# Two-layer latent and context block with four branches and routed experts

A Trainium2 kernel in raw Bass, and a series of changes to it. Each change is traced through the code, then its result is given.

Each layer runs as stages on the Pool, tensor, scalar and vector queues, and `leave()` separates the stages with a drain and a wait on `stage`. The sync queue streams weight blocks into `ring`, which has four slots; `ring_in` reports a landed block and `ring_used` a consumed one. In the expert stage eight trips of two experts run: Pool loads `pair` and copies `xg`, the vector queue builds `put`, and the tensor queue writes gate and up products to `ps` banks 0 to 3, turns the hidden rows through banks 4 and 7, and writes the down projection to banks 5 and 6. ACT copies that into `ysb`, combining matmuls scatter it into banks `c % 4`, and the vector queue adds each bank into `acc`. The semaphores `e_put`, `e_hid`, `e_y`, `e_comb` and `e_acc` order these steps, and `at` adds the counts of earlier layers.

## The inputs

The reference program's inputs, by name, type and shape:

~~~text
x: float32 [1, 512, 1024]
c: float32 [1, 1024]
ctx: float32 [1, 256, 1024]
c_ctx: float32 [1024]
w_mod: float32 [2, 1024, 6144]
b_mod: float32 [2, 6144]
w_in: float32 [2, 1024, 5392]
attn_sink: float32 [2, 8]
na_rpb: float32 [2, 8, 15, 31]
conv_w: float32 [2, 31, 512]
conv_b: float32 [2, 512]
conv_ln_g: float32 [2, 512]
conv_ln_b: float32 [2, 512]
mlstm_gate_b: float32 [2, 16]
w_branch: float32 [2, 4, 512, 1024]
w_gate: float32 [2, 1024, 4096]
b_gate: float32 [2, 4096]
w_out: float32 [2, 1024, 1024]
ln1_g: float32 [2, 1024]
ln1_b: float32 [2, 1024]
w_router: float32 [2, 1024, 16]
w_exp_gate: float32 [2, 16, 1024, 1024]
w_exp_up: float32 [2, 16, 1024, 1024]
w_exp_down: float32 [2, 16, 1024, 1024]
ln2_g: float32 [2, 1024]
ln2_b: float32 [2, 1024]
~~~

## The kernel

This version passes the check below. Parts that the changes do not touch are left out, as marked.

~~~python
import concourse.bass as bass
from concourse import mybir
from contextlib import ExitStack, contextmanager
import numpy as np
P = 128
D = 1024
KD = D // P
DEPTH = 2
LAT, CTX = 512, 256
TOK = LAT + CTX
TL, TC = LAT // P, CTX // P
NT = TL + TC
GRID_W = 64
HD = 64
HEADS = 8
MH = 4
MU = 2 * MH
KS = 31
HALO = KS // 2
BW = 512
FB = BW // P
NBR = 4
E = 16
CAPL, CAPC = 2 * LAT // E, 2 * CTX // E
CAP = CAPL + CAPC
EPS = 1e-6
NEG = -1e30
ALPHA = float((2.0 * DEPTH) ** 0.25)
QSCALE = float(HD ** -0.5)
MSCALE = float(P ** -0.5)
RING = 4
NCH = 512
DROWS = 16
LSEG, CSEG = LAT + 2 * HALO, CTX + 2 * HALO
WORK = 16500
MV = P + 1
MOD_BLOCKS = 6 * D // NCH
IN_BLOCKS = 11
B_IN = MOD_BLOCKS
B_MERGE = B_IN + IN_BLOCKS
B_OUT = B_MERGE + 2 * 2 * NBR
B_EXP = B_OUT + 2
LAYER_BLOCKS = B_EXP + 6 * E
LAYER_SIGNALS = """
conv_part merge_part out_part mod_bias_in params_in mod_row mod_out xhat x_in0 x_in1 conv_zero rope_in
bias_in0 bias_in1 a_rcp a_scaled a_max rows1_in x1_in router_in slots slots_out rows2_in acc_zero e_put
pair_in xg x2 x_out mod_cols h_done xhat_T conv_glu ab_out rope_done rope_rot conv_sum conv_sq conv_sumsq
a_exp a_scores a_probT a_turned a_out a_values d_out m_cum m_diag m_rows m_scores m_arg m_keys m_weights m_num
m_mm m_kw m_state m_outer o_sig o_mm o_gated o_out o_turned z_part p_y xn h2_done xn_T r_logits r_aff r_affT
r_slotT g_out g_mm e_acc e_hid e_turned e_hidT e_y e_comb var std conv_sig conv_cent conv_var conv_std
conv_normed m_abs m_log m_exps m_arg2 m_gate m_carried z_gate p_var p_std r_cent r_exp e_sil q_var q_std
ab_part d_part
""".split()
def tiles_out(l):
    return NT if l < DEPTH - 1 else TL
def units(l):
    return [(kind, h, n) for kind in "AB" for h in range(HEADS) for n in range(tiles_out(l))]
def local_keys(kind, n):
    if n >= TL:
        return 0, 0
    if kind == "B":
        return 0, LAT
    return max(n - 1, 0) * P, min(n + 2, TL) * P
class Chain:
    def __init__(self, eng, sem):
        self.eng, self.sem, self.n, self.at = eng, sem, 0, None
    def __call__(self, ins):
        self.n += 1
        ins.then_inc(self.sem, 1)
    def wait(self, lag=0):
        self.eng.wait_ge(self.sem, self.n - lag if self.at is None else self.at + self.n - lag)
class Signal:
    turns = 1
    def __init__(self, sem):
        self.sem, self.before, self.now = sem, 0, 0
    def by(self, k):
        self.now += k * Signal.turns
        return self.sem, k
    def at(self, v):
        return self.sem, v + self.before
    def next_layer(self):
        self.before, self.now = self.before + self.now, 0
@contextmanager
def turns(eng, n):
    Signal.turns = n
    with eng.Fori(0, n) as i:
        yield i
    Signal.turns = 1
class Parts:
    def __init__(self, sem, ring_used, layer, order, count):
        self.signal, self.place, n = sem, {}, 0
        self.ring_used, self.first = ring_used, layer * LAYER_BLOCKS
        for b, j in order:
            last = j == (count[b] if isinstance(count, dict) else count) - 1
            n += not last
            self.place[b, j] = None if last else n
    def by(self, b, j):
        return (self.ring_used, 1) if self.place[b, j] is None else self.signal.by(1)
    def of(self, b, j):
        n = self.place[b, j]
        return (self.ring_used, self.first + b + 1) if n is None else self.signal.at(n)
def build(nc, A, out):
    f32 = mybir.dt.float32
    ALU = mybir.AluOpType
    ACT = mybir.ActivationFunctionType
    AX = mybir.AxisListType.X
    ctx = ExitStack()
    with ctx:
        def sb(name, shape):
            return ctx.enter_context(nc.sbuf_tensor(name, shape, f32))
        sems = {n: Signal(ctx.enter_context(nc.semaphore(n))) for n in LAYER_SIGNALS}
        for n in ("stage_done", "ring_used", "const_in", "silu", "act_own", "dve_own",
                  *(f"ring_in{i}" for i in range(RING))):
            sems[n] = ctx.enter_context(nc.semaphore(n))
        def S(name, l=None):
            assert (name in LAYER_SIGNALS) == (l is not None), name
            return sems[name]
        mod_d = nc.dram_tensor("mod_d", (DEPTH, 2, 6 * D), f32, kind="Internal").ap()
        x_d = nc.dram_tensor("x_d", (NT, P, D), f32, kind="Internal").ap()
        slot_d = nc.dram_tensor("slot_d", (DEPTH, 2, E, TOK), f32, kind="Internal").ap()
# ... lines 121 to 132 left out
        ps = ctx.enter_context(nc.psum_tensor("ps", [P, 8, 512], f32))
# ... lines 134 to 138 left out
        def cut(t, at, *shape):
            n = int(np.prod(shape))
            assert at + n <= t.shape[1], (at, n, t.shape)
            v = t[:, at:at + n]
            if len(shape) == 2:
                v = v.rearrange("p (a b) -> p a b", a=shape[0])
            if len(shape) == 3:
                v = v.rearrange("p (a b c) -> p a b c", a=shape[0], b=shape[1])
            return v, at + n
# ... lines 148 to 223 left out
        def conv_parts(l):
            order = [(B_IN + b, j) for j in range(FB) for b in range(2)]
            return Parts(S("conv_part", l), ring_used, l, order, FB)
        def ab_groups(l):
            g = [(2, j, FB, "f", "qA") for j in range(FB)]
            g += [(3, j, 2 + NT, "f", "kA") for j in range(2)] + [(3, 2 + t, 2 + NT, "t", "vA") for t in range(NT)]
            g += [(4, j, FB, "f", "qB") for j in range(FB)] + [(5, j, FB, "f", "kB") for j in range(FB)]
            return g + [(6, t, NT, "t", "vB") for t in range(NT)]
        def d_groups(l):
            g = [(7, j, FB, "f", "qD") for j in range(FB)] + [(8, j, FB, "f", "kD") for j in range(FB)]
            return g + [(9, t, NT, "t", "vD") for t in range(NT)]
        def group_parts(name, l, groups):
            return Parts(S(name, l), ring_used, l, [(B_IN + g[0], g[1]) for g in groups],
                         {B_IN + g[0]: g[2] for g in groups})
        def merge_parts(l):
            order = [(B_MERGE + 2 * i + b, j) for i in range(2 * NBR) for j in range(FB) for b in range(2)]
            return Parts(S("merge_part", l), ring_used, l, order, FB)
        def out_parts(l):
            order = [(B_OUT + half, t) for t in range(tiles_out(l)) for half in range(2)]
            return Parts(S("out_part", l), ring_used, l, order, tiles_out(l))
        block = ctx.enter_context(nc.Block())
        class Stages:
            def __init__(self, eng):
                self.eng, self.k = eng, 0
            def leave(self):
                self.eng.drain().then_inc(stage, 1)
                self.k += 1
                self.eng.wait_ge(stage, 4 * self.k)
        state = {}
        def layer(l):
# ... lines 254 to 256 left out
                def load(src, k=KD):
                    nonlocal n
                    if n >= RING:
                        sp.wait_ge(ring_used, n + 1 - RING)
                    sp.dma_start(ring[:, n % RING, 0:k, :], src).then_inc(ring_in[n % RING], 16)
                    n += 1
                def cols(w, c):
                    return w[:, c:c + NCH].rearrange("(k p) n -> p k n", p=P)
# ... lines 265 to 286 left out
            def _(pool):
                st = state.setdefault("pool", Stages(pool))
                load = nc.gpsimd.dma_start
                def x_tile(l, t):
                    if l:
                        return x_d[t]
                    return A["x"][0, t * P:(t + 1) * P, :] if t < TL else A["ctx"][0, (t - TL) * P:(t - TL + 1) * P, :]
# ... lines 294 to 300 left out
                load(mgate_b[:, :, :], A["b_gate"][l]).then_inc(*S("params_in", l).by(16))
                pool.wait_ge(*S("mod_row", l).at(MOD_BLOCKS))
                load(mod_d[l], mod_row[0:2, :]).then_inc(*S("mod_out", l).by(16))
                pool.wait_ge(*S("mod_out", l).at(16))
                pool.wait_ge(*S("params_in", l).at(64))
                st.leave()
                for t in range(NT):
                    if t >= 2:
                        pool.wait_ge(*S("xhat", l).at(t - 1))
                    load(xin[:, t % 2, :], x_tile(l, t)).then_inc(*S(f"x_in{t % 2}", l).by(16))
                st.leave()
                nc.gpsimd.memset(cpad, 0.0).then_inc(*S("conv_zero", l).by(1))
                load(rope_t, A["rope"][:, 0:2 * LAT].rearrange("p (a n) -> p a n", a=2)).then_inc(*S("rope_in", l).by(16))
                load(rot, A["rope"][:, 2 * LAT:2 * LAT + P]).then_inc(*S("rope_in", l).by(16))
                st.leave()
                st.leave()
                pool.wait_ge(*S("rope_in", l).at(32))
                st.leave()
                def load_bias(h):
                    load(bias[:, h % 2, :], A["bias"][l, :, h, :]).then_inc(*S(f"bias_in{h % 2}", l).by(16))
                load_bias(0)
                load_bias(1)
                for u, (kind, h, n) in enumerate(units(l)):
                    lo, hi = local_keys(kind, n)
                    nk = hi - lo + CTX
                    pool.wait_ge(*S("a_rcp", l).at(u + 1))
                    nc.gpsimd.tensor_scalar(prob[:, u % 3, 0:nk], prob[:, u % 3, 0:nk], soft[:, u % 4, 6:7],
                                            None, ALU.mult).then_inc(*S("a_scaled", l).by(1))
                    if kind == "B" and n == 0 and 1 <= h < HEADS - 1:
                        pool.wait_ge(*S("a_max", l).at(u))
                        load_bias(h + 1)
                st.leave()
                for _ in range(4):
                    st.leave()
                for v, src in enumerate((mod_d[l, 0:1, 2 * D:3 * D], mod_d[l, 1:2, 2 * D:3 * D],
                                         A["ln1_g"][l:l + 1, :], A["ln1_b"][l:l + 1, :])):
                    load(rows1[:, v, :], src.to_broadcast([P, D])).then_inc(*S("rows1_in", l).by(16))
                for t in range(full):
                    load(x1[:, t, :], x_tile(l, t)).then_inc(*S("x1_in", l).by(16))
                pool.wait_ge(*S("rows1_in", l).at(64))
                pool.wait_ge(*S("x1_in", l).at(16 * full))
                st.leave()
                load(wr, A["w_router"][l].rearrange("(k p) e -> p k e", p=P)).then_inc(*S("router_in", l).by(16))
                pool.wait_ge(*S("slots", l).at(1))
                for v, row in enumerate((slotR, affR)):
                    load(slot_d[l, v, :, 0:full * P], row[0:E, 0:full * P]).then_inc(*S("slots_out", l).by(16))
                pool.wait_ge(*S("slots_out", l).at(32))
                pool.wait_ge(*S("router_in", l).at(16))
                st.leave()
                st.leave()
                for v, src in enumerate((mod_d[l, 0:1, 5 * D:6 * D], mod_d[l, 1:2, 5 * D:6 * D],
                                         A["ln2_g"][l:l + 1, :], A["ln2_b"][l:l + 1, :])):
                    load(rows2[:, v, :], src.to_broadcast([P, D])).then_inc(*S("rows2_in", l).by(16))
                nc.gpsimd.memset(acc, 0.0).then_inc(*S("acc_zero", l).by(1))
                with turns(pool, E // 2) as i:
                    for j in range(2):
                        e = i * 2 + j
                        pool.wait_ge(*S("e_put", l).at(i * 2 + j))
                        for v in range(2):
                            load(pair[0:CAPL, v, 0:LAT], slot_d[l, v, bass.ds(e, 1), 0:LAT].to_broadcast([CAPL, LAT])
                                 ).then_inc(*S("pair_in", l).by(16))
                            if full == NT:
                                load(pair[CAPL:CAP, v, LAT:TOK],
                                     slot_d[l, v, bass.ds(e, 1), LAT:TOK].to_broadcast([CAPC, CTX])
                                     ).then_inc(*S("pair_in", l).by(16))
                        pool.wait_ge(ring_used, i * 12 + (l * LAYER_BLOCKS + B_EXP + 6 * j - 2))
                        for s, src in enumerate((xgA, xgB)):
                            nc.gpsimd.tensor_copy(xg[:, s * 4:s * 4 + 4, :],
                                                  src[:, :, bass.ds(e, 1), :].rearrange("p k a c -> p k (a c)")
                                                  ).then_inc(*S("xg", l).by(1))
                pool.wait_ge(*S("rows2_in", l).at(64))
                st.leave()
                for t in range(full):
                    pool.wait_ge(*S("x2", l).at(t + 1))
                    dst = x_d[t] if l < DEPTH - 1 else out[0, t * P:(t + 1) * P, :]
                    load(dst, x1[:, t, :]).then_inc(*S("x_out", l).by(16))
                pool.wait_ge(*S("x_out", l).at(16 * full))
                st.leave()
            @block.tensor
            def _(pe):
                st = state.setdefault("pe", Stages(pe))
                mm = nc.tensor.matmul
                n = l * LAYER_BLOCKS
                if l == 0:
                    pe.wait_ge(S("const_in"), 48)
                    pe.wait_ge(S("silu"), 1)
                def take():
                    nonlocal n
                    pe.wait_ge(ring_in[n % RING], 16 * (n // RING + 1))
                    n += 1
                    return (n - 1) % RING
                def feature_major(bank, slot, c, kb, src, toks):
                    for a, b, bk in toks:
                        for k in range(kb):
                            last = mm(ps[:, bank + bk, 0:b - a], ring[:, slot, k, c:c + P], src[:, k, a:b],
                                      start=k == 0, stop=k == kb - 1)
                    return last
                def token_major(dst, slot, c0, c1, src, t, kb=KD):
                    for k in range(kb):
                        last = mm(dst, src[:, k, t * P:(t + 1) * P], ring[:, slot, k, c0:c1], start=k == 0, stop=k == kb - 1)
                    return last
                full = tiles_out(l)
                even = [(0, TOK // 2, 0), (TOK // 2, TOK, 1)]
                some = even if full == NT else [(0, LAT, 0)]
# ... lines 405 to 587 left out
                    if t < full:
                        if t >= 2:
                            pe.wait_ge(*S("p_y", l).at(t - 1))
                        for half in range(2):
                            token_major(ps[:, 2 * (t % 2) + half, :], slots[half], 0, NCH, zT, t
                                        ).then_inc(*op.by(B_OUT + half, t))
                    if t:
                        pe.wait_ge(*S("xn", l).at(t))
                        if t >= 3:
                            pe.wait_ge(*S("h2_done", l).at(t - 2))
                        for k in range(KD):
                            o = 2 * D + (t - 1) % 2 * D + k * P
                            last = nc.tensor.transpose(psf[:, o:o + P], xn[:, (t - 1) * D + k * P:(t - 1) * D + (k + 1) * P], ident)
                        last.then_inc(*S("xn_T", l).by(1))
                st.leave()
                pe.wait_ge(*S("router_in", l).at(16))
                for t in range(full):
                    for k in range(KD):
                        last = mm(ps[:, 0, t * E:(t + 1) * E], h_v[:, k, t * P:(t + 1) * P], wr[:, k, :],
                                  start=k == 0, stop=k == KD - 1)
                last.then_inc(*S("r_logits", l).by(1))
                pe.wait_ge(*S("r_aff", l).at(1))
                for t in range(full):
                    last = nc.tensor.transpose(psf[0:E, 2 * 512 + t * P:2 * 512 + (t + 1) * P], aff[:, t, :], ident)
                last.then_inc(*S("r_affT", l).by(1))
                pe.wait_ge(*S("slots", l).at(1))
                for t in range(full):
                    last = nc.tensor.transpose(ps[:, 4, t * E:(t + 1) * E], slotR[0:E, t * P:(t + 1) * P], ident[0:E, 0:E])
                last.then_inc(*S("r_slotT", l).by(1))
                st.leave()
                g = 0
                for k in range(KD):
                    for part in range(3 if full == NT else 2):
                        if g >= 4:
                            pe.wait_ge(*S("g_out", l).at(g - 3))
                        ts = range(TL) if part < 2 else range(TC)
                        for t in ts:
                            tok = (t if part < 2 else TL + t) * D + k * P
                            rhs = pick_l[:, t, 8 * part:8 * part + 8, :] if part < 2 else pick_c[:, t, :, :]
                            last = mm(ps[:, g % 4, :], xn[:, tok:tok + P], rhs, start=t == 0, stop=t == ts[-1])
                        last.then_inc(*S("g_mm", l).by(1))
                        g += 1
                st.leave()
                m = CAP if full == NT else CAPL
                ncomb = 2 * full
                n0 = n
                with turns(pe, E // 2) as i:
                    for j in range(2):
                        def ready(b):
                            q = n0 + 6 * j + b
                            pe.wait_ge(ring_in[q % RING], i * (16 * 12 // RING) + 16 * (q // RING + 1))
                            return q % RING
                        pe.wait_ge(*S("xg", l).at(i * 4 + 2 * j + 2))
                        pe.wait_ge(*S("e_acc", l).at(i * 2 * ncomb + ncomb * j))
                        for b in range(4):
                            s = ready(b)
                            for k in range(KD):
                                last = mm(ps[0:m, b, :], xg[:, k, 0:m], ring[:, s, k, :], start=k == 0, stop=k == KD - 1)
                            last.then_inc(ring_used, 1)
                        for half in range(2):
                            pe.wait_ge(*S("e_hid", l).at(i * 4 + 2 * j + half + 1))
                            for b in range(4):
                                k = 4 * half + b
                                dst, src = ps[:, 4 + 3 * half, b * CAP:b * CAP + m], hid[0:m, k * P:(k + 1) * P]
                                if b == 0:
                                    mm(dst, src, ident[0:m, 0:m], start=True, stop=True)
                                else:
                                    last = nc.tensor.transpose(dst, src, ident[0:m, 0:m])
                            last.then_inc(*S("e_turned", l).by(1))
                        pe.wait_ge(*S("e_hidT", l).at(i * 4 + 2 * j + 2))
                        for b in range(2):
                            s = ready(4 + b)
                            for k in range(KD):
                                last = mm(ps[0:m, 5 + b, :], hidT[:, k, 0:m], ring[:, s, k, :], start=k == 0, stop=k == KD - 1)
                            last.then_inc(ring_used, 1)
                        pe.wait_ge(*S("e_put", l).at(i * 2 + j + 1))
                        for b in range(2):
                            pe.wait_ge(*S("e_y", l).at(i * 4 + 2 * j + b + 1))
                            for t in range(full):
                                c = b * full + t
                                if c >= 4:
                                    pe.wait_ge(*S("e_acc", l).at(i * 2 * ncomb + (ncomb * j + c - 3)))
                                r = slice(0, CAPL) if t < TL else slice(CAPL, CAP)
                                mm(ps[:, c % 4, :], put[r, t * P:(t + 1) * P], ysb[r, b * NCH:(b + 1) * NCH],
                                   start=True, stop=True).then_inc(*S("e_comb", l).by(1))
                n += 6 * E
                st.leave()
                st.leave()
            @block.scalar
            def _(act):
                st = state.setdefault("act", Stages(act))
                fn = nc.scalar.activation
                own = state.setdefault("act_own", Chain(act, S("act_own")))
                if l == 0:
                    act.wait_ge(S("const_in"), 48)
                    fn(s2T[:, :, :], s2T[:, :, :], ACT.Silu).then_inc(S("silu"), 1)
                full = tiles_out(l)
                ctx_out = full == NT
                def even(v):
                    return v.rearrange("p (a n) -> p a n", a=2)
                st.leave()
                def modulate(t, base, v, done):
                    s = 0 if t < TL else 1
                    for k in range(KD):
                        last = fn(h_v[:, k, t * P:(t + 1) * P], psf[:, base + k * P:base + (k + 1) * P], ACT.Identity,
                                  bias=modc[:, v, k, s:s + 1], scale=modc[:, v + 1, k, s:s + 1])
                    last.then_inc(*done.by(1))
                for t in range(NT + 1):
                    if t < NT:
                        act.wait_ge(*S("var", l).at(t + 1))
                        fn(stat[:, t % 2, 15:16], stat[:, t % 2, 14:15], ACT.Sqrt).then_inc(*S("std", l).by(1))
                    if t:
                        act.wait_ge(*S("xhat_T", l).at(t))
                        modulate(t - 1, (t - 1) % 2 * D, 0, S("h_done", l))
                st.leave()
                pa = conv_parts(l)
                for j in range(FB):
                    act.wait_ge(*pa.of(B_IN + 1, j))
                    if j >= 1:
                        act.wait_ge(*S("conv_glu", l).at(j))
                    b = 4 * (j % 2) + 2
                    last = fn(csg[:, 0:LAT], ps[:, b, :], ACT.Sigmoid)
                    if ctx_out:
                        last = fn(csg[:, LAT:TOK], ps[:, b + 1, 0:CTX], ACT.Sigmoid)
                    last.then_inc(*S("conv_sig", l).by(1))
                st.leave()
                def copies(name, groups, done):
                    pa = group_parts(name, l, groups)
# ... lines 716 to 815 left out
                                act.wait_ge(*S("z_part", l).at(g - 1))
                            bank, bcol = 4 * (g % 2), mgate_b[:, i, half * FB + j:half * FB + j + 1]
                            if ctx_out:
                                last = fn(even(mg_s[:, g % 2, :]), ps[:, bank:bank + 2, 0:TOK // 2], ACT.Sigmoid, bias=bcol)
                            else:
                                last = fn(mg_s[:, g % 2, 0:LAT], ps[:, bank, :], ACT.Sigmoid, bias=bcol)
                            last.then_inc(*S("z_gate", l).by(1))
                            g += 1
                st.leave()
                for t in range(full + 1):
                    if t < full:
                        for v in range(2):
                            act.wait_ge(*S("p_var", l).at(2 * t + v + 1))
                            fn(stat[:, v, 15:16], stat[:, v, 14:15], ACT.Sqrt).then_inc(*S("p_std", l).by(1))
                    if t:
                        act.wait_ge(*S("xn_T", l).at(t))
                        modulate(t - 1, 2 * D + (t - 1) % 2 * D, 2, S("h2_done", l))
                st.leave()
                act.wait_ge(*S("r_cent", l).at(1))
                fn(aff[:, 0:full, :], aff[:, 0:full, :], ACT.Exp).then_inc(*S("r_exp", l).by(1))
                st.leave()
                g = 0
                for k in range(KD):
                    for part in range(3 if ctx_out else 2):
                        act.wait_ge(*S("g_mm", l).at(g + 1))
                        s = part // 2
                        dst = (xgA if k < 4 else xgB)[:, k % 4, :, :]
                        dst = dst[:, 8 * part:8 * part + 8, 0:CAPL] if part < 2 else dst[:, :, CAPL:CAP]
                        fn(dst, ps[:, g % 4, :].rearrange("p (e c) -> p e c", e=E if s else 8), ACT.Identity,
                           bias=modc[:, 2, k, s:s + 1], scale=modc[:, 3, k, s:s + 1]).then_inc(*S("g_out", l).by(1))
                        g += 1
                st.leave()
                m = CAP if ctx_out else CAPL
                r0 = l * LAYER_BLOCKS + B_EXP
                with turns(act, E // 2) as i:
                    for j in range(2):
                        for half in range(2):
                            act.wait_ge(ring_used, i * 12 + (r0 + 6 * j + 2 * half + 1))
                            fn(hid[0:m, half * NCH:(half + 1) * NCH], ps[0:m, 2 * half, :], ACT.Silu).then_inc(*S("e_sil", l).by(1))
                        for half in range(2):
                            act.wait_ge(*S("e_turned", l).at(i * 4 + 2 * j + half + 1))
                            fn(hidT[:, 4 * half:4 * half + 4, 0:m],
                               ps[:, 4 + 3 * half, 0:4 * CAP].rearrange("p (k c) -> p k c", k=4)[:, :, 0:m],
                               ACT.Copy).then_inc(*S("e_hidT", l).by(1))
                        for half in range(2):
                            act.wait_ge(ring_used, i * 12 + (r0 + 6 * j + 4 + half + 1))
                            act.wait_ge(*S("e_comb", l).at(i * 4 * full + 2 * full * j))
                            fn(ysb[0:m, half * NCH:(half + 1) * NCH], ps[0:m, 5 + half, :], ACT.Copy).then_inc(*S("e_y", l).by(1))
                st.leave()
                for t in range(full):
                    act.wait_ge(*S("q_var", l).at(t + 1))
                    fn(stat[:, 0, 15:16], stat[:, 0, 14:15], ACT.Sqrt).then_inc(*S("q_std", l).by(1))
                st.leave()
            @block.vector
            def _(dve):
                st = state.setdefault("dve", Stages(dve))
                V = nc.vector
                own = state.setdefault("dve_own", Chain(dve, S("dve_own")))
                full = tiles_out(l)
                ctx_out = full == NT
                nt = full * P
                r0 = l * LAYER_BLOCKS
                def even(v):
                    return v.rearrange("p (a n) -> p a n", a=2)
                def result(bank, v):
                    if ctx_out:
                        return ps[:, bank:bank + 2, 0:TOK // 2], even(v)
                    return ps[:, bank, :], v[:, 0:LAT]
                def standardise(src, dst, sf, var, std, count):
                    for half in range(2):
                        own(V.bn_stats(sf[:, 6 * half:6 * half + 6], src[:, half * 512:(half + 1) * 512]))
                    own.wait()
                    own(V.bn_aggr(sf[:, 12:14], sf[:, 0:12]))
                    own.wait()
                    V.tensor_scalar(sf[:, 14:15], sf[:, 13:14], EPS, None, ALU.add).then_inc(*var.by(1))
                    dve.wait_ge(*std.at(count))
                    own(V.reciprocal(sf[:, 16:17], sf[:, 15:16]))
                    own.wait()
                    return V.tensor_scalar(dst, src, sf[:, 12:13], sf[:, 16:17], ALU.subtract, ALU.mult)
                dve.wait_ge(*S("mod_bias_in", l).at(16))
                for c in range(MOD_BLOCKS):
                    dve.wait_ge(ring_used, r0 + c + 1)
                    V.tensor_tensor(mod_row[0:2, c * NCH:(c + 1) * NCH], ps[0:2, c % 2, :],
                                    mod_bias[0:2, c * NCH:(c + 1) * NCH], ALU.add).then_inc(*S("mod_row", l).by(1))
                dve.wait_ge(*S("mod_cols", l).at(1))
                for v in range(4):
                    src = ps[:, 2, v * 2 * KD:(v + 1) * 2 * KD].rearrange("p (k s) -> p k s", k=KD)
                    V.tensor_scalar(modc[:, v, :, :], src, float(v % 2), None, ALU.add)
                st.leave()
                for t in range(NT):
                    dve.wait_ge(*S(f"x_in{t % 2}", l).at(16 * (t // 2 + 1)))
                    if t >= 2:
                        dve.wait_ge(*S("xhat_T", l).at(t - 1))
# ... lines 909 to 1025 left out
                for d in range(2):
                    c = slice(d * MH, (d + 1) * MH)
                    F = ps[:, 0, d * NT * MH:(d + 1) * NT * MH].rearrange("p (t m) -> p t m", t=NT)
# ... lines 1029 to 1038 left out
                    def diagonal(col):
                        own(V.tensor_tensor(mA[:, 0:MH, :], idb, col(0).unsqueeze(2).to_broadcast([P, MH, P]), ALU.mult))
                        V.tensor_tensor(mA[:, MH:MU, :], idb, col(1).unsqueeze(2).to_broadcast([P, MH, P]), ALU.mult
                                        ).then_inc(*S("m_diag", l).by(1))
# ... lines 1043 to 1148 left out
                def affine(x, row_g, row_b, done):
                    own(V.tensor_tensor(x, x, row_g, ALU.mult))
                    own.wait()
                    done(V.tensor_tensor(x, x, row_b, ALU.add))
# ... lines 1153 to 1169 left out
                lg = ps[:, 0, 0:full * E].rearrange("p (t e) -> p t e", t=full)
                af = aff[:, 0:full, :]
                def over_e(v):
                    return v.unsqueeze(2).to_broadcast([P, full, E])
                own(V.tensor_reduce(rsm[:, 0, 0:full], lg, AX, ALU.max))
                own.wait()
                V.tensor_tensor(af, lg, over_e(rsm[:, 0, 0:full]), ALU.subtract).then_inc(*S("r_cent", l).by(1))
                dve.wait_ge(*S("r_exp", l).at(1))
                own(V.tensor_reduce(rsm[:, 1, 0:full], af, AX, ALU.add))
                own.wait()
                own(V.reciprocal(rsm[:, 2, 0:full], rsm[:, 1, 0:full]))
                own.wait()
                V.tensor_tensor(af, af, over_e(rsm[:, 2, 0:full]), ALU.mult).then_inc(*S("r_aff", l).by(1))
                dve.wait_ge(*S("r_affT", l).at(1))
                own(V.tensor_copy(affR[0:E, 0:nt], psf[0:E, 2 * 512:2 * 512 + nt]))
                own(V.tensor_copy(left[0:E, 0:nt], psf[0:E, 2 * 512:2 * 512 + nt]))
                own.wait()
                for a, b, cap in ((0, LAT, CAPL), (LAT, TOK, CAPC))[:2 if ctx_out else 1]:
                    for _ in range(cap // 8):
                        own(V.max(top8[0:E, :], left[0:E, a:b]))
                        own.wait()
                        own(V.match_replace(left[0:E, a:b], top8[0:E, :], left[0:E, a:b], -1.0))
                        own.wait()
                own(V.tensor_scalar(left[0:E, 0:nt], left[0:E, 0:nt], 0.0, None, ALU.is_lt))
                own.wait()
                for a, b in ((0, LAT), (LAT, TOK))[:2 if ctx_out else 1]:
                    own(V.tensor_tensor_scan(took[0:E, a:b], left[0:E, a:b], left[0:E, a:b], 0.0, ALU.add, ALU.max))
                own.wait()
                own(V.tensor_tensor(took[0:E, 0:nt], took[0:E, 0:nt], left[0:E, 0:nt], ALU.mult))
                own.wait()
                V.tensor_scalar(slotR[0:E, 0:nt], took[0:E, 0:nt], -1.0, None, ALU.add).then_inc(*S("slots", l).by(1))
                dve.wait_ge(*S("r_slotT", l).at(1))
                own(V.tensor_copy(slotT[:, 0:full, :], ps[:, 4, 0:full * E].rearrange("p (t e) -> p t e", t=full)))
                own.wait()
                for t in range(full):
                    cap = CAPL if t < TL else CAPC
                    V.tensor_tensor(pick_l[:, t, :, :] if t < TL else pick_c[:, t - TL, :, :],
                                    slot_row[:, 0:cap].unsqueeze(1).to_broadcast([P, E, cap]),
                                    slotT[:, t, :].unsqueeze(2).to_broadcast([P, E, cap]), ALU.is_equal)
                st.leave()
                st.leave()
                m = CAP if ctx_out else CAPL
                nload = 4 if ctx_out else 2
                r0e = l * LAYER_BLOCKS + B_EXP
                dve.wait_ge(*S("acc_zero", l).at(1))
                ncomb = 2 * full
                with turns(dve, E // 2) as i:
                    for j in range(2):
                        dve.wait_ge(*S("pair_in", l).at(i * 32 * nload + 16 * nload * (j + 1)))
                        for a, b, r in ((0, LAT, slice(0, CAPL)), (LAT, TOK, slice(CAPL, CAP)))[:2 if ctx_out else 1]:
                            last = V.scalar_tensor_tensor(put[r, a:b], pair[r, 0, a:b], slot_col[r, :], pair[r, 1, a:b],
                                                          ALU.is_equal, ALU.mult)
                        last.then_inc(*S("e_put", l).by(1))
                        for half in range(2):
                            dve.wait_ge(*S("e_sil", l).at(i * 4 + 2 * j + half + 1))
                            dve.wait_ge(ring_used, i * 12 + (r0e + 6 * j + 2 * half + 2))
                            c = slice(half * NCH, (half + 1) * NCH)
                            V.tensor_tensor(hid[0:m, c], hid[0:m, c], ps[0:m, 2 * half + 1, :], ALU.mult
                                            ).then_inc(*S("e_hid", l).by(1))
                        for c in range(ncomb):
                            half, t = c // full, c % full
                            dve.wait_ge(*S("e_comb", l).at(i * 2 * ncomb + (ncomb * j + c + 1)))
                            a = acc[:, t, half * NCH:(half + 1) * NCH]
                            V.tensor_tensor(a, a, ps[:, c % 4, :], ALU.add).then_inc(*S("e_acc", l).by(1))
                st.leave()
                for t in range(full):
                    x, a = x1[:, t, :], acc[:, t, :]
                    own(V.tensor_tensor(a, a, rows2[:, t // TL, :], ALU.mult))
                    own.wait()
                    own(V.scalar_tensor_tensor(x, x, ALPHA, a, ALU.mult, ALU.add))
                    own.wait()
                    own(standardise(x, x, stat[:, 0, :], S("q_var", l), S("q_std", l), t + 1))
                    own.wait()
                    affine(x, rows2[:, 2, :], rows2[:, 3, :], lambda ins: ins.then_inc(*S("x2", l).by(1)))
                st.leave()
        for l in range(DEPTH):
            layer(l)
            for sem in sems.values():
                if isinstance(sem, Signal):
                    sem.next_layer()
def count_outs(l, order, j):
    return sum(c < tiles_out(l) for c in order[:j])
_DIRECT = ["x", "ctx", "w_mod", "b_mod", "attn_sink", "mlstm_gate_b", "w_branch", "w_gate", "w_out", "ln1_g", "ln1_b",
           "w_router", "w_exp_gate", "w_exp_up", "w_exp_down", "ln2_g", "ln2_b"]
def _layouts(inputs):
    a = {n: np.ascontiguousarray(inputs[n]) for n in _DIRECT}
    f = np.float32
    def col_major(v):
        return np.moveaxis(v.reshape(v.shape[:-1] + (-1, P)), -1, 0)
    a["cT"] = np.ascontiguousarray(np.stack([col_major(inputs["c"][0]), col_major(inputs["c_ctx"])], axis=-1))
    w = inputs["w_in"]
    o = {"qA": 0, "kA": 512, "vA": 640, "qB": 768, "kB": 1280, "vB": 1792, "ca": 2304, "cg": 2816, "qD": 3328,
         "kD": 3840, "vD": 4352, "oD": 4864, "g": 5376}
    blk = np.zeros((DEPTH, IN_BLOCKS, D, NCH), f)
    for i, name in ((0, "ca"), (1, "cg"), (2, "qA"), (4, "qB"), (5, "kB"), (6, "vB"), (7, "qD"), (8, "kD"), (9, "vD"),
                    (10, "oD")):
        blk[:, i] = w[:, :, o[name]:o[name] + NCH]
    for r in range(2):
        k = w[:, :, o["kA"] + r * HD:o["kA"] + (r + 1) * HD]
        blk[:, 3, :, 2 * r * HD:(2 * r + 1) * HD] = k
        blk[:, 3, :, (2 * r + 1) * HD:(2 * r + 2) * HD] = k
    blk[:, 3, :, 2 * P:3 * P] = w[:, :, o["vA"]:o["vA"] + P]
    blk[:, 3, :, 3 * P:3 * P + 16] = w[:, :, o["g"]:o["g"] + 16]
    a["w_in"] = np.ascontiguousarray(blk.reshape(DEPTH, IN_BLOCKS, KD, P, NCH).transpose(0, 1, 3, 2, 4))
    cc = np.concatenate([inputs["conv_w"].transpose(0, 2, 1), inputs["conv_b"][..., None],
                         inputs["conv_ln_g"][..., None], inputs["conv_ln_b"][..., None]], axis=-1)
    a["conv_c"] = np.ascontiguousarray(cc.reshape(DEPTH, FB, P, KS + 3).transpose(0, 2, 1, 3))
    a["b_gate"] = np.ascontiguousarray(inputs["b_gate"].reshape(DEPTH, NBR, KD, P).transpose(0, 3, 1, 2))
# ... lines 1278 to 1304 left out
def kernel(**inputs):
    import concourse.bacc as _bacc
    from concourse.bass_utils import run_bass_kernel_spmd as _run
    inputs = {n: np.asarray(v) for n, v in inputs.items()}
    arrays = _layouts(inputs)
    nc = _bacc.Bacc("TRN2", target_bir_lowering=False, num_devices=1)
    args = {n: nc.dram_tensor(f"in_{n}", v.shape, mybir.dt.from_np(v.dtype), kind="ExternalInput").ap()
            for n, v in arrays.items()}
    out = nc.dram_tensor("out_x", (1, LAT, D), mybir.dt.float32, kind="ExternalOutput").ap()
    build(nc, args, out)
    r = _run(nc, [{f"in_{n}": v for n, v in arrays.items()}], core_ids=[0])
    return r.results[0]["out_x"]
~~~

## The check

Each version is built for the chip and then run in the instruction-level simulator with its race detector on. The run must end, and the outputs must be finite and agree with the reference within bounds. A version can fail by a data race (a PSUM bank conflict among them), a semaphore race, a deadlock, NaN or inf, wrong values, a read of memory that it has not written, or a refusal by the build. The simulator fills memory that was never written with NaN and refuses most reads of bytes that still belong to an earlier tile.

## Change 1, to the kernel above

~~~diff
--- before.py
+++ after.py
@@ -355,7 +355,7 @@
                 with turns(pool, E // 2) as i:
                     for j in range(2):
                         e = i * 2 + j
-                        pool.wait_ge(*S("e_put", l).at(i * 2 + j))
+                        pool.wait_ge(*S("e_put", l).at(i * 2 + j + 1))
                         for v in range(2):
                             load(pair[0:CAPL, v, 0:LAT], slot_d[l, v, bass.ds(e, 1), 0:LAT].to_broadcast([CAPL, LAT])
                                  ).then_inc(*S("pair_in", l).by(16))
@@ -631,6 +631,7 @@
                 m = CAP if full == NT else CAPL
                 ncomb = 2 * full
                 n0 = n
+                pe.drain().then_inc(*S("e_comb", l).by(1))
                 with turns(pe, E // 2) as i:
                     for j in range(2):
                         def ready(b):
@@ -638,7 +639,7 @@
                             pe.wait_ge(ring_in[q % RING], i * (16 * 12 // RING) + 16 * (q // RING + 1))
                             return q % RING
                         pe.wait_ge(*S("xg", l).at(i * 4 + 2 * j + 2))
-                        pe.wait_ge(*S("e_acc", l).at(i * 2 * ncomb + ncomb * j))
+                        pe.wait_ge(*S("e_acc", l).at(i * 2 * ncomb + ncomb * j + 1))
                         for b in range(4):
                             s = ready(b)
                             for k in range(KD):
@@ -660,13 +661,13 @@
                             for k in range(KD):
                                 last = mm(ps[0:m, 5 + b, :], hidT[:, k, 0:m], ring[:, s, k, :], start=k == 0, stop=k == KD - 1)
                             last.then_inc(ring_used, 1)
-                        pe.wait_ge(*S("e_put", l).at(i * 2 + j + 1))
+                        pe.wait_ge(*S("e_put", l).at(i * 2 + j + 2))
                         for b in range(2):
                             pe.wait_ge(*S("e_y", l).at(i * 4 + 2 * j + b + 1))
                             for t in range(full):
                                 c = b * full + t
                                 if c >= 4:
-                                    pe.wait_ge(*S("e_acc", l).at(i * 2 * ncomb + (ncomb * j + c - 3)))
+                                    pe.wait_ge(*S("e_acc", l).at(i * 2 * ncomb + (ncomb * j + c - 2)))
                                 r = slice(0, CAPL) if t < TL else slice(CAPL, CAP)
                                 mm(ps[:, c % 4, :], put[r, t * P:(t + 1) * P], ysb[r, b * NCH:(b + 1) * NCH],
                                    start=True, stop=True).then_inc(*S("e_comb", l).by(1))
@@ -1213,6 +1214,8 @@
                 r0e = l * LAYER_BLOCKS + B_EXP
                 dve.wait_ge(*S("acc_zero", l).at(1))
                 ncomb = 2 * full
+                dve.drain().then_inc(*S("e_put", l).by(1))
+                dve.drain().then_inc(*S("e_acc", l).by(1))
                 with turns(dve, E // 2) as i:
                     for j in range(2):
                         dve.wait_ge(*S("pair_in", l).at(i * 32 * nload + 16 * nload * (j + 1)))
@@ -1228,7 +1231,7 @@
                                             ).then_inc(*S("e_hid", l).by(1))
                         for c in range(ncomb):
                             half, t = c // full, c % full
-                            dve.wait_ge(*S("e_comb", l).at(i * 2 * ncomb + (ncomb * j + c + 1)))
+                            dve.wait_ge(*S("e_comb", l).at(i * 2 * ncomb + (ncomb * j + c + 2)))
                             a = acc[:, t, half * NCH:(half + 1) * NCH]
                             V.tensor_tensor(a, a, ps[:, c % 4, :], ALU.add).then_inc(*S("e_acc", l).by(1))
                 st.leave()
~~~

The change adds one increment each to `e_comb`, `e_put` and `e_acc` ahead of the expert loops, and raises by one the waits on them in the Pool, tensor and vector loops. Two things are to be checked: whether every raised wait has a count that its producer reaches without waiting on the waiter, and whether ACT's write of `ysb` comes after the previous expert's last matmul reading it.

Each new increment sits on a drain ahead of its loop. The tensor queue's waits for nothing inside the loop; the vector queue's two follow `acc_zero`, which Pool's memset signals before its own loop. For expert e with `ncomb` 12, Pool's `e_put` count e + 1 is the drain and the e earlier `put`s, and the tensor queue's e + 2 adds the current one, which needs `pair_in`. The opening `e_acc` count 12e + 1 is the drain and all earlier additions. Within an expert, `c - 2` is the drain and additions 0 to `c - 4`; addition k needs the drain and matmuls 0 to k, already issued. `by` records each drain once, so the second layer's `before` includes it.

ACT's `e_comb` count of 12e is now met with one matmul of expert e - 1 outstanding. ACT first waits `ring_used` for expert e's down projection, though. Those matmuls stand behind the opening `e_acc` wait, so every addition of expert e - 1 is done, and the last one waited for 12e + 1, its final matmul included. `ysb` is written after its readers.

Verdict: it passes the check.

Result: the version passed the check.

## Change 2, on top of change 1

~~~diff
--- before.py
+++ after.py
@@ -860,7 +860,7 @@
                                ACT.Copy).then_inc(*S("e_hidT", l).by(1))
                         for half in range(2):
                             act.wait_ge(ring_used, i * 12 + (r0 + 6 * j + 4 + half + 1))
-                            act.wait_ge(*S("e_comb", l).at(i * 4 * full + 2 * full * j))
+                            act.wait_ge(*S("e_comb", l).at(i * 4 * full + 2 * full * j + 1))
                             fn(ysb[0:m, half * NCH:(half + 1) * NCH], ps[0:m, 5 + half, :], ACT.Copy).then_inc(*S("e_y", l).by(1))
                 st.leave()
                 for t in range(full):
~~~

The change raises by one the `e_comb` count that the scalar queue waits for before it copies each half of the down projection into `ysb`. Two things are to be checked: whether the tensor queue reaches that count before it waits on the `e_y` that this copy signals, and whether the count covers all of the previous expert's matmuls reading `ysb`.

With `full` 6 the new count is 12e + 1 for expert e. `pe.drain().then_inc(*S("e_comb", l).by(1))` supplies 1 ahead of the loop, and each expert's 12 combining matmuls supply one apiece. Expert 0 needs only the drain's 1. For a later expert the tensor queue issues all 12e earlier matmuls before that expert's first block, hence before its `e_y` wait. Those matmuls wait for their own expert's `put`, for its additions and for its `e_y`, which ACT has signalled before it arrives here.

Expert e's own combining matmuls stand behind `e_y` at 2e + 1, which the copy of half 0 signals. When that copy waits, 12e + 1 can therefore only be the drain and all 12e earlier matmuls, so every reader of the previous `ysb` is finished. Half 1 may see a larger count, but it follows half 0 on the same queue and the count never falls. In the second layer `full` is 4, the count is 8e + 1 over 8 matmuls each, and `before` contains the first layer's drain.

Verdict: it passes the check.

Result: the version passed the check.

## Change 3, to the kernel above

~~~diff
--- before.py
+++ after.py
@@ -666,7 +666,7 @@
                             for t in range(full):
                                 c = b * full + t
                                 if c >= 4:
-                                    pe.wait_ge(*S("e_acc", l).at(i * 2 * ncomb + (ncomb * j + c - 3)))
+                                    pe.wait_ge(*S("e_acc", l).at(i * 2 * ncomb + (ncomb * j + c - 2)))
                                 r = slice(0, CAPL) if t < TL else slice(CAPL, CAP)
                                 mm(ps[:, c % 4, :], put[r, t * P:(t + 1) * P], ysb[r, b * NCH:(b + 1) * NCH],
                                    start=True, stop=True).then_inc(*S("e_comb", l).by(1))
~~~

The change raises by one the `e_acc` count that the tensor queue waits for before each combining matmul with `c >= 4`. Two things are to be checked: whether the new count covers the vector queue's read of `ps[:, c % 4, :]` from four matmuls earlier, and whether the vector queue can reach that count from the `e_comb` increments of matmuls already issued.

In the first layer `ncomb` is 12. Matmul `c` writes bank `c % 4`, whose previous reader in the same expert is addition `c - 4`. The vector queue increments `e_acc` once per addition, in the order of `c`, so a count of 12e + `c - 2` means that additions 0 to `c - 3` are done. At expert 0 and `c = 4` the count is 2, and bank 0's reader is addition 0. At `c = 11` it is 9, and bank 3's reader is addition 7. The bank is free each time, with one addition to spare.

Addition k waits for `e_comb` at 12e + k + 1, which matmuls 0 to k supply. The count needs addition `c - 3`, so matmuls 0 to `c - 3`, and the tensor queue has issued 0 to `c - 1` before this wait. Matmuls 0 to 3 carry no `e_acc` wait of their own. The tensor queue has also passed `e_hid` at 2e + 2, so the vector queue has only additions left for this expert. The second layer, with `c` up to 7, meets the same inequality.

Verdict: it passes the check.

Result: the version passed the check.

## Change 4, on top of change 2

~~~diff
--- before.py
+++ after.py
@@ -639,7 +639,7 @@
                             pe.wait_ge(ring_in[q % RING], i * (16 * 12 // RING) + 16 * (q // RING + 1))
                             return q % RING
                         pe.wait_ge(*S("xg", l).at(i * 4 + 2 * j + 2))
-                        pe.wait_ge(*S("e_acc", l).at(i * 2 * ncomb + ncomb * j + 1))
+                        pe.wait_ge(*S("e_acc", l).at(i * 2 * ncomb + ncomb * j))
                         for b in range(4):
                             s = ready(b)
                             for k in range(KD):
@@ -661,7 +661,7 @@
                             for k in range(KD):
                                 last = mm(ps[0:m, 5 + b, :], hidT[:, k, 0:m], ring[:, s, k, :], start=k == 0, stop=k == KD - 1)
                             last.then_inc(ring_used, 1)
-                        pe.wait_ge(*S("e_put", l).at(i * 2 + j + 2))
+                        pe.wait_ge(*S("e_put", l).at(i * 2 + j + 1))
                         for b in range(2):
                             pe.wait_ge(*S("e_y", l).at(i * 4 + 2 * j + b + 1))
                             for t in range(full):
~~~

The change lowers by one the counts of two tensor-queue waits in the expert loop: the `e_acc` wait that opens an expert and the `e_put` wait before its combining matmuls. Two things are to be checked: whether the current expert's `put` is complete before the combining matmuls read it, and whether the previous expert's last addition into `acc` has read its `ps` bank before the next expert's matmuls overwrite it.

In the version it starts from, the drains keep `e_put` and `e_acc` one ahead of the `put`s and additions done. `e_put` at e + 1 is now met without the current `put`. By then the tensor queue has waited for `e_hid` at 2e + 2, signalled by the second `hid` multiplication, and the first multiplication lies between it and the `put` instructions. `put` is taken as complete here, and the failure below does not depend on it.

`e_acc` at 12e is now met by the drain and 12e - 1 additions. For expert 1, 12 covers additions 0 to 10 of expert 0. Addition 11 reads bank 11 % 4 = 3. Expert 1's blocks `b` 0 to 2 overwrite banks last read by additions 8, 9 and 10, which are done.

Block `b = 3` writes `ps[0:m, 3, :]`. Besides that `e_acc` wait, the waits between expert 0's last matmul and this block are on `xg`, from Pool, and `ring_in`, from weight loads, and neither follows addition 11. The matmul's write and the vector queue's read of bank 3 can collide.

Verdict: it fails with a data race.

Result: the version failed with a data race.

~~~text
PsumBankConflict: PSUM bank conflict (core 0): PE WRITE(ps) and the earlier DVE READ(ps) both use PSUM bank 3, partitions 0-31, and nothing orders them: the earlier instruction is DVE instruction #1550 and engine PE is only synchronized with DVE instructions through #1549. Two engines may not access one 2048-byte PSUM bank within the same 32-partition quadrant at the same time, reads included and whether or not their bytes overlap (here partitions 0-127 on DVE and 0-95 on PE): the bank is one single-ported RAM per partition and the hardware does not arbitrate. On trn2 the NEFF runs to completion and NRT reports TRAINIUM_NC_ERROR_TYPE_PSUM_COLLISION (NRT_EXEC_COMPLETED_WITH_ERR, code 1004), a colliding read can return corrupted data and a colliding Activation or DVE write is mostly dropped; measured for every pairing of a PE write, an Activation read or write and a DVE read or write in one block, clean across quadrants and across banks. Order the two with a semaphore wait, or put them on different banks. (neuron-cc's scheduler fences such pairs, in a pass concourse does not run; Tile serializes the accesses to each PSUM bank.)
[cut]
~~~
